# A change to a kernel

A Trainium2 kernel in Tile. Each change is traced through the code before it is run; then its result is given, and at the end why.

## The inputs

From the reference program:

~~~python
D_MODEL = 1024
BATCH = 1
SEQ = 1024
DEPTH = 2
DEC_BATCH = 1
DEC_SEQ = 512
PAST_LEN = 128
GRID_W = 64
BLOCK = 128
EPS = 1e-6
ROPE_THETA = 10000.0
A_HEADS = 8
A_KV_HEADS = 2
A_HEAD_DIM = 64
A_GROUP = A_HEADS // A_KV_HEADS
A_WIDTH = A_HEADS * A_HEAD_DIM
A_KV_WIDTH = A_KV_HEADS * A_HEAD_DIM
B_HEADS = 4
B_KEY_DIM = 64
B_VAL_DIM = 128
RET_CHUNK = 128
B_QK_WIDTH = B_HEADS * B_KEY_DIM
B_V_WIDTH = B_HEADS * B_VAL_DIM
C_HEADS = 16
C_KV_HEADS = 2
C_HEAD_DIM = 64
C_GROUP = C_HEADS // C_KV_HEADS
C_WIDTH = C_HEADS * C_HEAD_DIM
C_KV_WIDTH = C_KV_HEADS * C_HEAD_DIM
WINDOW = 128
REL_BUCKETS = 32
REL_MAX_DIST = 128
AB_SPLITS = [A_WIDTH, A_KV_WIDTH, A_KV_WIDTH, A_WIDTH, B_QK_WIDTH, B_QK_WIDTH, B_V_WIDTH, B_V_WIDTH]
AB_IN = sum(AB_SPLITS)
AB_OUT = A_WIDTH + B_V_WIDTH
C_IN = 2 * C_WIDTH + 2 * C_KV_WIDTH
C_OUT = C_WIDTH
N_EVEN = (DEPTH + 1) // 2
N_ODD = DEPTH // 2
kernel_name = 'hybrid_axial_retention_window_encoder'
F32 = jnp.float32
def setup_inputs(seed: int = 0) -> dict:
    key = jax.random.key(seed)
    ks = jax.random.split(key, 12)
    nrm = jax.random.normal
    base_decay = np.log(-np.log(1.0 - 2.0 ** (-5.0 - np.arange(B_HEADS)))).astype(np.float32)
    return {
        'x_prompt': nrm(ks[0], (BATCH, SEQ, D_MODEL), F32),
        'x_sample': nrm(ks[1], (DEC_BATCH, DEC_SEQ, D_MODEL), F32),
        'norm_g': 1.0 + 0.02 * nrm(ks[2], (DEPTH, D_MODEL), F32),
        'w_in_ab': nrm(ks[3], (N_EVEN, D_MODEL, AB_IN), F32) * (D_MODEL ** -0.5),
        'qk_norm_a': 1.0 + 0.02 * nrm(ks[4], (N_EVEN, 2, A_HEAD_DIM), F32),
        'ret_decay': jnp.asarray(base_decay) + 0.05 * nrm(ks[5], (N_EVEN, 2, B_HEADS), F32),
        'w_out_ab': nrm(ks[6], (N_EVEN, AB_OUT, D_MODEL), F32) * (AB_OUT ** -0.5),
        'w_in_c': nrm(ks[7], (N_ODD, D_MODEL, C_IN), F32) * (D_MODEL ** -0.5),
        'sink_c': 0.5 * nrm(ks[8], (N_ODD, C_HEADS), F32),
        'w_out_c': nrm(ks[9], (N_ODD, C_OUT, D_MODEL), F32) * (C_OUT ** -0.5),
        'rel_bias': 0.5 * nrm(ks[10], (REL_BUCKETS, C_HEADS), F32),
        'final_norm': 1.0 + 0.02 * nrm(ks[11], (D_MODEL,), F32),
    }
def setup_inputs(seed=0):
    import zlib
    import numpy as np
    out = dict(_drawn_inputs(seed))
    spreads = {}
    factors = {'norm_g': 3.317, 'qk_norm_a': 8.0, 'sink_c': 64.0, 'final_norm': 8.002}
    for name, (base, spread) in spreads.items():
        noise = np.random.default_rng([zlib.crc32(name.encode()), seed]).standard_normal(out[name].shape)
        drawn = base * np.exp(spread * noise) if base else spread * noise
        out[name] = __import__('jax').numpy.asarray(drawn.astype(out[name].dtype))
    for name, factor in factors.items():
        out[name] = (out[name] * factor).astype(out[name].dtype)
    return out
~~~

## The kernel

This version passes the check below. Parts that the changes do not touch are left out, as marked.

~~~python
import numpy as np
import concourse.bass as bass
import concourse.tile as tile
from concourse import mybir
from concourse.masks import make_identity
from concourse._compat import with_exitstack
F32 = mybir.dt.float32
F32R = mybir.dt.float32r
AF = mybir.ActivationFunctionType
ALU = mybir.AluOpType
AX = mybir.AxisListType
PSUM = bass.MemoryType.PSUM
DRAM = bass.MemoryType.DRAM
P = 128
D = 1024
KT = D // P
NB = 12
SEQS = ((0, 8), (8, 12))
NG = 3
GB = 4
CW = 256
ORDER = (2, 0, 1)
BLOCKS = tuple(t * GB + j for t in ORDER for j in range(GB))
PAIRS = tuple(b // 2 for b in BLOCKS[::2])
EPS = 1e-6
PRE_A = 23
POST_A = 2
LAG_B = 4
RATE_C, RATE_T = 3.40, 3.40
NEG = -1e30
@with_exitstack
def trunk_kernel(ctx, tc, x, xT, wab, woab, wc, woc, gT, qkg, ret, sink, relb, fng,
                 ropeA, ropeB, dist, kdist, qdist, onehot, wmask, out_p0, out_p1, out_s):
    nc = tc.nc
    dma = nc.sync.dma_start
    const = ctx.enter_context(tc.tile_pool(name="const", bufs=1))
    xp = ctx.enter_context(tc.tile_pool(name="xp", bufs=1))
    wp = ctx.enter_context(tc.tile_pool(name="wp", bufs=1))
    st = ctx.enter_context(tc.tile_pool(name="st", bufs=1))
    wk = ctx.enter_context(tc.tile_pool(name="wk", bufs=1))
    pp = ctx.enter_context(tc.tile_pool(name="pp", bufs=1, space=PSUM))
    dr = ctx.enter_context(tc.tile_pool(name="dr", bufs=1, space=DRAM))
    BUFS = dict(E=12, S4=3, S2=3, H=4, Q=8, T=2, O=2)
    SIZE = dict(E=512, S4=1024, S2=512, H=512, Q=512, T=512, O=512)
    def buf(tag, name, n=None, dt=F32):
        t = wk.tile([P, SIZE[tag]], dt, tag=tag, name=name, bufs=BUFS[tag])
        return t if n is None else t[:, :n]
    def ps_s(name):
        return pp.tile([P, 512], F32, tag="s", name=name, bufs=5)
    def ps_t(name):
        return pp.tile([P, 512], F32, tag="s", name=name, bufs=5)
    ring = dict(all=[0, 1, 2], fill=[0, 1, 2], out=[0, 1, 2], i=0)
    def ps_p(name, use="fill"):
        free = ring[use]
        ring["i"] = next(i % 3 for i in range(ring["i"] + 1, ring["i"] + 4) if i % 3 in free)
        return pp.tile([P, 512], F32, tag=f"pj{ring['i']}", name=name, bufs=1)
    def ps_any(name):
        return ps_p(name, "all")
    def small(name, n, bufs=2):
        return st.tile([P, n], F32, tag=name, name=name, bufs=bufs)
    order = mybir.DependencyInfo(mybir.DependencyClass.NoSync, mybir.DependencyReason.DATA)
    pace = dict(after=None, marks=[], lag=5)
    def mark(i):
        pace["marks"].append(i.ins.name)
    def paced(fn):
        m = pace["marks"]
        pace["after"] = m[-1 - pace["lag"]] if len(m) > pace["lag"] else None
        fn()
        pace["after"] = None
    def mm(ps, lhsT, rhs, start, stop):
        i = nc.tensor.matmul(ps, lhsT=lhsT, rhs=rhs, start=start, stop=stop)
        if pace["after"] is not None:
            tc.add_manual_dep(i.ins, pace["after"], order, reason="a filler keeps to its place in the pipeline")
            pace["after"] = None
        return i
    def bcast(ap, n):
        return bass.AP(ap.tensor, ap.offset, [[0, P], [1, n]])
    def rstd_of(ss, n, width, r=None):
        ms = small("ms", 8, 3)[:, :width]
        nc.vector.tensor_scalar(ms, ss, 1.0 / n, EPS, ALU.mult, ALU.add)
        if r is None:
            r = small("rstd", 8, 4)[:, :width]
        nc.gpsimd.tensor_tensor(r, ms, nhalf[:, :width], ALU.pow)
        return r
    def scale_pool(o, i, s):
        nc.gpsimd.tensor_scalar(o, i, s, 1.0, ALU.mult, ALU.mult)
    def split(hi, lo, src, scale, pool=False):
        if scale is None:
            nc.scalar.activation(hi, src, AF.Copy)
            nc.vector.tensor_tensor(lo, src, hi.bitcast(F32), ALU.subtract)
        else:
            if pool:
                scale_pool(hi, src, scale)
            else:
                nc.scalar.activation(hi, src, AF.Copy, scale=scale)
            nc.vector.scalar_tensor_tensor(lo, src, scale, hi.bitcast(F32), ALU.mult, ALU.subtract)
    X = {}
    def new_x(k, t):
        for s in "hl":
            X[s, k, t] = xp.tile([P, 512], F32R, tag=f"x{s}{k}{t}", name=f"x{s}{k}{t}")
    def split_x(src, k, t, scale, pool=False):
        new_x(k, t)
        split(X["h", k, t], X["l", k, t], src, scale, pool)
    def load_w(arr, c, tag, lo=None, hook=None, ks=range(KT)):
        ts = {}
        for i in (k // 2 for k in ks[::2]):
            raw = wp.tile([P, 2 * CW], F32, tag="wraw", name="wraw", bufs=2)
            dma(out=raw, in_=arr[c, :, 2 * i:2 * i + 2, :].rearrange("p k n -> p (k n)"))
            w = wp.tile([P, 2, 2 * CW], F32R, tag=tag, name=tag, bufs=4)
            nc.gpsimd.tensor_scalar(w[:, 0, :], raw, 1.0, 1.0, ALU.mult, ALU.mult)
            (lo or nc.gpsimd).tensor_tensor(w[:, 1, :], raw, w[:, 0, :].bitcast(F32), ALU.subtract)
            ts[i] = w
            if hook is not None:
                hook(i)
        def get(s, k, a=0, n=CW):
            o = (k % 2) * CW + a
            return ts[k // 2][:, s, o:o + n]
        return get
    def proj_tm_k(ps, w, b, k, ks=range(KT)):
        t, o = b // GB, (b % GB) * P
        xh, xl = X["h", k, t][:, o:o + P], X["l", k, t][:, o:o + P]
        mm(ps, xh, w(0, k), k == ks[0], False)
        mm(ps, xh, w(1, k), False, False)
        mm(ps, xl, w(0, k), False, k == ks[-1])
    def proj_tm(ps, w, b, ks=range(KT)):
        for k in ks:
            proj_tm_k(ps, w, b, k, ks)
    def proj_pair(w, b, name):
        ps = ps_any(name)
        for j in range(2):
            proj_tm(ps[:, j * CW:(j + 1) * CW], w, b + j)
        return ps
    def proj_fm_k(ps, w, a, t, k, ks=range(KT)):
        mm(ps, w(0, k, a, P), X["h", k, t], k == ks[0], False)
        mm(ps, w(0, k, a, P), X["l", k, t], False, False)
        mm(ps, w(1, k, a, P), X["h", k, t], False, k == ks[-1])
    def transpose(o, i):
        return nc.tensor.transpose(o, i, ident)
    def sumsq(src, acc):
        junk = buf("O", "junk", src.shape[-1])
        nc.scalar.activation(junk, src, AF.Square, accum_out=acc)
    def block_rstd(parts, r=None):
        ss = small("ss", 4, 4)[:, :len(parts)]
        for i, p in enumerate(parts):
            sumsq(p, ss[:, i:i + 1])
        tot = small("ssum", 1, 4)
        nc.vector.tensor_reduce(tot, ss, AX.X, ALU.add)
        return rstd_of(tot, D, 1, r)
    def to_x(blocks, t, layer):
        for k in range(KT):
            ps = ps_t("trx")
            for j in range(GB):
                transpose(ps[:, j * P:(j + 1) * P], blocks[j][k // 4][:, (k % 4) * P:(k % 4 + 1) * P])
            split_x(ps, k, t, g_sb[:, layer * KT + k:layer * KT + k + 1])
    def load_block(src, name, tag="E"):
        hs = []
        for i in range(2):
            h = buf(tag, f"{name}{i}")
            dma(out=h, in_=src[:, i * 512:(i + 1) * 512])
            hs.append(h)
        return hs
    def gate_pieces(w, j, k, t, gd, scale):
        ps = ps_p("psg")
        for kk in range(KT):
            proj_fm_k(ps, w, j * P, t, kk)
            if kk < KT - 1:
                yield
        with tc.high_priority():
            if scale is None:
                th = z = buf("T", "th")
                src = ps
            else:
                src = z = buf("T", "gz")
                nc.vector.tensor_tensor(z, ps, scale(t), ALU.mult)
                th = buf("T", "th")
            nc.scalar.activation(th, src, AF.Tanh, scale=0.5)
            if scale is None:
                nc.vector.scalar_tensor_tensor(z, th, 1.0, src, ALU.add, ALU.mult)
            else:
                nc.gpsimd.tensor_scalar(th, th, 1.0, 1.0, ALU.add, ALU.mult)
                nc.gpsimd.tensor_tensor(z, th, z, ALU.mult)
            dma(out=gd[k][t], in_=z)
        yield
    def gate_stream(warr, c0, gd, scale=None):
        for c in range(4):
            w = load_w(warr, c0 + c, "wg")
            for t in ORDER:
                for j in range(2):
                    yield from gate_pieces(w, j, 2 * c + j, t, gd, scale)
    class Fill:
        def __init__(self, gen, rate):
            self.gens, self.rate, self.acc = [gen], rate, 0.0
        def step(self):
            self.acc += self.rate
            while self.acc >= 1.0:
                self.acc -= 1.0
                paced(self.one)
        def one(self):
            while self.gens:
                try:
                    return next(self.gens[0])
                except StopIteration:
                    self.gens.pop(0)
        def rest(self):
            while self.gens:
                self.one()
    def stage(name):
        s = wp.tile([P, 2, 2 * CW], F32R, tag="wg", name=name, bufs=4)
        return s[:, 0, :].bitcast(F32), s[:, 1, :].bitcast(F32)
    def mix_fm(t, ks, od, gd):
        for k in ks:
            o, g = stage("mo")
            dma(out=o, in_=od[k][t])
            dma(out=g, in_=gd[k][t])
            nc.gpsimd.tensor_tensor(o, o, g, ALU.mult)
            split_x(o, k, t, 0.5)
            yield
    def out_proj_fm(t, warr, ks, res, dst, finish, prev, lo):
        acc = buf("T", "acc")
        for c in range(4):
            w = load_w(warr, c, "w", lo, None, ks)
            for a in range(2):
                k = 2 * c + a
                y, sq = stage("y")
                dma(out=y, in_=res(k))
                ps = ps_p("pso")
                for kk in ks:
                    proj_fm_k(ps, w, a * P, t, kk, ks)
                    if kk != ks[-1]:
                        yield
                for side in ahead[:1] + (prev or []):
                    next(side, None)
                nc.vector.tensor_tensor(y, ps, y, ALU.add)
                dma(out=dst[k][t], in_=y)
                nc.scalar.activation(sq if k else acc, y, AF.Square)
                if k:
                    nc.gpsimd.tensor_tensor(acc, acc, sq, ALU.add)
                yield
        dg, one = stage("dg")
        nc.gpsimd.memset(one[:, :P], 1.0)
        ps = ps_s("ssq")
        for j in range(GB):
            mm(ps[:, j:j + 1], acc[:, j * P:(j + 1) * P], one[:, 0:1], True, True)
        r = rstd_of(ps[:, :GB], D, GB)
        ps = ps_s("R")
        for j in range(GB):
            nc.vector.tensor_scalar(dg[:, j * P:(j + 1) * P], ident, r[:, j:j + 1], None, ALU.mult)
            mm(ps[:, j * P:(j + 1) * P], one[:, :P], dg[:, j * P:(j + 1) * P], True, True)
        rb = buf("T", "rb")
        nc.scalar.activation(rb, ps, AF.Copy)
        yield
        def fin():
            for k in range(KT):
                y = stage("yn")[0] if prev is None else buf("Q", "yn")
                dma(out=y, in_=dst[k][t])
                finish(t, k, y, rb)
                yield
        if prev is None:
            late.append(fin())
        else:
            yield from fin()
    late, ahead = [], []
    def drain(gens):
        while gens:
            for _ in gens.pop():
                pass
    def out_proj(t, warr, ks, res, finish):
        x1 = [load_block(res(t * GB + j), "xr") for j in range(GB)]
        for c in range(4):
            with tc.high_priority():
                w = load_w(warr, c, "wg" if c % 2 else "w", nc.vector, None, ks)
            for j in range(GB):
                ps = ps_any("pso")[:, :CW]
                proj_tm(ps, w, t * GB + j, ks)
                sl = x1[j][c // 2][:, (c % 2) * CW:(c % 2 + 1) * CW]
                with tc.high_priority():
                    nc.vector.tensor_tensor(sl, ps, sl, ALU.add)
        finish(t, x1)
    def scratch(name):
        return [[dr.tile([P, 512], F32, name=f"{name}{k}{t}")[:] for t in range(NG)] for k in range(KT)]
    o_ab, g_ab, o_c, g_c = scratch("oab"), scratch("gab"), scratch("oc"), scratch("gc")
    x1_d = {b: dr.tile([P, D], F32, name=f"x1d{b}")[:] for b in range(GB, 2 * GB)}
    x1T_d, x2T_d = scratch("x1T"), scratch("x2T")
    q_d = [[dr.tile([P, 512], F32, name=f"qd{g}_{b}")[:] for b in range(NB)] for g in range(2)]
    brow_d = dr.tile([16, 512], F32, name="browd")[:]
    btab_d = dr.tile([16, P, 512], F32, name="btabd")[:]
    sp_d = {(n, g, i): dr.tile([P, 1024 if i == 0 else 512], F32, name=f"sp{n}{g}{i}")[:]
            for n in ("ak", "av", "ch", "cl", "cv") for g in range(2) for i in range(2)}
    ident = const.tile([P, P], F32, name="ident")
    make_identity(nc, ident)
    nhalf = const.tile([P, 8], F32, name="nhalf")
    nc.vector.memset(nhalf, -0.5)
    g_sb = const.tile([P, 3 * KT], F32, name="g_sb")
    lg = const.tile([P, 8], F32, name="lg")
    kdec = const.tile([P, 8], F32, name="kdec")
    cdec = const.tile([P, 8], F32, name="cdec")
    sink_s = const.tile([P, 16], F32, name="sink_s")
    rs = const.tile([P, NB], F32, name="rs")
    nc.vector.memset(rs, 0.0)
    def load_xt(t, k):
        xt = buf("Q", "xt")
        dma(out=xt, in_=xT[k][:, t * 512:(t + 1) * 512])
        split_x(xt, k, t, g_sb[:, k:k + 1], t > 0)
    def block_stats(t):
        for b in range(t * GB, t * GB + GB):
            block_rstd(load_block(x[b], "xb", "H"), rs[:, b:b + 1])
    dma(out=g_sb, in_=gT)
    nc.scalar.activation(rs, rs, AF.Tanh)
    wkv = load_w(wab, 4, "w", None, lambda i: [load_xt(0, k) for k in ((0, 1), (2, 3, 4, 5), (6, 7), ())[i]])
    for t in range(1, NG):
        for k in range(KT):
            load_xt(t, k)
    wq0 = load_w(wab, 5, "wg")
    def rope_table(i):
        tab = buf("S4", "tab").rearrange("p (f b d) -> p f b d", f=2, b=8)
        dma(out=tab, in_=ropeA)
        qk = buf("E", "qkg_s", 128)
        dma(out=qk, in_=bcast(qkg[i:i + 1], 128))
        if i == 0:
            nc.vector.tensor_scalar(qk, qk, 0.125, None, ALU.mult)
        for f in range(2):
            nc.vector.tensor_tensor(tab[:, f], tab[:, f], qk[:, f * 64:f * 64 + 64].unsqueeze(1)
                                    .to_broadcast([P, 8, 64]), ALU.mult)
        return tab
    def rope_norm(z, tb, nh, pos, tab, outs):
        tb = tb.rearrange("p (b h d) -> p b h d", b=2, h=nh)
        nc.scalar.activation(tb, z, AF.Square)
        ss = small("ssa", 8)[:, :2 * nh]
        nc.vector.tensor_reduce(ss.rearrange("p (b h) -> p b h", b=2), tb, AX.X, ALU.add)
        r = rstd_of(ss, 64, 2 * nh).rearrange("p (b h) -> p b h", b=2)
        nc.vector.tensor_tensor(z, z, r.unsqueeze(3).to_broadcast([P, 2, nh, 64]), ALU.mult)
        cosb, sinb = tab[:, 0, pos:pos + 2, :], tab[:, 1, pos:pos + 2, :]
        for f in range(2):
            nc.gpsimd.tensor_tensor(
                tb[:, :, :, f * 32:f * 32 + 32], z[:, :, :, (1 - f) * 32:(2 - f) * 32],
                sinb[:, :, f * 32:f * 32 + 32].unsqueeze(2).to_broadcast([P, 2, nh, 32]), ALU.mult)
        nc.vector.tensor_tensor(z, z, cosb.unsqueeze(2).to_broadcast([P, 2, nh, 64]), ALU.mult)
        for j in range(2):
            for o in outs(j):
                nc.vector.tensor_tensor(o, z[:, j], tb[:, j], ALU.add)
    def seq_tiles(dt, *names):
        return [[buf("S4", n + "0", None, dt), buf("S2", n + "1", None, dt)] for n in names]
    def at(pair, b):
        return pair[0][:, b * P:(b + 1) * P] if b < 8 else pair[1][:, (b - 8) * P:(b - 7) * P]
    def group(pair, t):
        return pair[0][:, t * 512:(t + 1) * 512] if t < 2 else pair[1]
    def spill(pair, name):
        for i in range(2):
            dma(out=sp_d[name, 1, i], in_=pair[i].bitcast(F32))
    def unspill(pair, name, i):
        nc.gpsimd.dma_start(out=pair[i], in_=sp_d[name, 1, i])
    kv_raw = []
    for p in range(NB // 2):
# ... lines 354 to 357 left out
        nc.scalar.activation(z, ps, AF.Copy)
        kv_raw.append(z.rearrange("p (b s h d) -> p b s h d", b=2, s=2, h=2))
        if p % 2:
            block_stats(p // 2)
    rq, rk = rope_table(0), rope_table(1)
    ws = [load_w(wab, 0, "w")]
    def q_pieces_a(g, w, tab, filler):
        for p in PAIRS if filler else range(NB // 2):
            b = 2 * p
            ps = (ps_p if filler else ps_any)("psq")
            for j in range(2):
                for k in range(KT):
                    proj_tm_k(ps[:, j * CW:(j + 1) * CW], w, b + j, k)
                    if k % 2 and (j, k) != (1, KT - 1):
                        yield
            z, tb = stage("zq") if filler else (buf("E", "zq"), buf("H", "tbq"))
            for j in range(2):
                nc.scalar.activation(z[:, j * CW:(j + 1) * CW], ps[:, j * CW:(j + 1) * CW], AF.Copy,
                                     scale=rs[:, b + j:b + j + 1])
            qd = [buf("Q", "qdw").rearrange("p (h c d) -> p h c d", h=4, c=2) for _ in range(2)]
            rope_norm(z.rearrange("p (b h d) -> p b h d", b=2, h=4), tb, 4, b % 8, tab,
                      lambda j: [qd[j][:, :, c, :] for c in range(2)])
            for j in range(2):
                dma(out=q_d[g][b + j], in_=qd[j].rearrange("p h c d -> p (h c d)"))
            yield
    def kv_pair(p):
        z = kv_raw[p]
        for j in range(2):
            nc.scalar.activation(z[:, j], z[:, j], AF.Copy, scale=rs[:, 2 * p + j:2 * p + j + 1])
        k = z[:, :, 0]
        rope_norm(k, buf("H", "tbk", 256), 2, (2 * p) % 8, rk, lambda j: [k[:, j]])
    def kv_group(t):
        for i in range(2):
            kk, vv = (buf("Q", n, None, F32R) for n in ("ks", "vs"))
            pt = ps_t("ptk")
            for j in range(GB):
# ... lines 394 to 397 left out
                nc.vector.tensor_tensor(vb[:, 64:128], z[:, 1, i, :], vb[:, 0:64].bitcast(F32), ALU.subtract)
            split(kk[0:64], kk[64:128], pt[0:64], None)
            for n, v in (("ak", kk), ("av", vv)):
                dma(out=group((sp_d[n, i, 0], sp_d[n, i, 1]), t), in_=v.bitcast(F32))
    dma(out=lg, in_=bcast(ret, 8))
# ... lines 403 to 405 left out
    dma(out=kd_s, in_=kdist)
# ... lines 407 to 409 left out
    dma(out=sink_s, in_=bcast(sink, 16))
    dist_s = buf("T", "dist_s", 256).rearrange("p (a i) -> p a i", a=2)
    dma(out=dist_s, in_=dist)
    qd_s = buf("T", "qd_s", 256).rearrange("p (a i) -> p a i", a=2)
    dma(out=qd_s, in_=qdist)
# ... lines 415 to 427 left out
    dma(out=ropeb, in_=ropeB)
# ... lines 429 to 432 left out
    def v4(t):
        return t.rearrange("p (b i) -> p b i", b=GB)
    def b_proj(w, b0):
        zs = []
        for j in range(0, GB, 2):
            ps = proj_pair(w, b0 + j, "psb")
            z = buf("E", "z")
            for i in range(2):
                nc.scalar.activation(z[:, i * CW:(i + 1) * CW], ps[:, i * CW:(i + 1) * CW], AF.Copy,
                                     scale=rs[:, b0 + j + i:b0 + j + i + 1])
            zs.append(z.rearrange("p (b d) -> p b d", b=2))
        return zs
    bmarks = []
    def retention(h, w, b0, b1):
# ... lines 447 to 452 left out
        tiles = []
        for i0 in parts:
# ... lines 455 to 485 left out
            for j in range(GB):
                mm(kvs[i0 // GB][:, j, :], kfb[:, j, :], vs[j], True, True)
                i = mm(pss[:, j, :], kT[:, j, :], qT[:, j, :], True, True)
            bmarks.append(i.ins.name)
            sT = v4(buf("E", "sT"))
            nc.vector.scalar_tensor_tensor(sT, pss, 0.125, mrel[:, h].unsqueeze(1).to_broadcast([P, GB, P]),
                                           ALU.mult, ALU.mult)
            tiles.append((vs, qfb, sT))
        return lambda: retain(h, b0, n, parts, tiles, stt, kvs)
    def retain(h, b0, n, parts, tiles, stt, kvs):
        for i in range(n - 1):
# ... lines 497 to 520 left out
    def bias_table():
        oh = buf("H", "oh")
        dma(out=oh[:32], in_=onehot)
        rb = buf("H", "rb", 16)
        dma(out=rb[:32], in_=relb)
        wm = buf("H", "wm")
        dma(out=wm[:16], in_=wmask)
        pb = ps_s("pb")
        mm(pb[:16], rb[:32], oh[:32], True, True)
        nc.vector.tensor_tensor(wm[:16], pb[:16], wm[:16], ALU.add)
        dma(out=brow_d, in_=wm[:16])
        dma(out=btab_d, in_=bass.AP(brow_d.tensor, brow_d.offset, [[512, 16], [0, P], [1, 512]]))
    tail = lambda: None
    for h in range(4):
        w = ws[h]
        if h < 3:
            ws.append(load_w(wab, h + 1, "w" if h % 2 else "wg"))
        for (b0, b1) in SEQS:
            tail, last = retention(h, w, b0, b1), tail
            last()
    class Back:
        def __init__(self, eget, n, vget, od, k0, t, j, gd):
            self.n, self.eget, self.vget, self.od, self.k0, self.t, self.j = n, eget, vget, od, k0, t, j
            self.e, self.gd = {}, gd
            self.po = None
        def T(self, kb):
            pt = ps_t("pte")
            for h in range(4):
                i = transpose(pt[:, h * P:(h + 1) * P], self.eget(h, kb))
            mark(i)
            self.e[kb] = eh, el = buf("H", "eh", None, F32R), buf("H", "el", None, F32R)
            split(eh, el, pt, None)
        def PV(self, kb):
            if kb == 0:
                self.po = ps_p("po", "out")
            po = self.po
            eh, el = self.e[kb]
            mm(po, self.vget(kb), eh, kb == 0, False)
            mm(po, self.vget(kb), el, False, kb == self.n - 1)
            if kb < self.n - 1:
                return
            with tc.high_priority():
                self.evac(po)
        def evac(self, po):
            lo = buf("O", "olo")[:64].rearrange("p (h q) -> p h q", h=4)
            nc.scalar.activation(lo, po[64:128].rearrange("p (h q) -> p h q", h=4), AF.Copy)
            oT = buf("O", "oT", 256).rearrange("p (a q) -> p a q", a=2)
            pov = po[0:64].rearrange("p (a c q) -> p a c q", a=2, c=2)
            lov = lo.rearrange("p (a c) q -> p a c q", c=2)
            for c in range(2):
                nc.vector.tensor_tensor(oT[64 * c:64 * c + 64], pov[:, :, c, :], lov[:, :, c, :], ALU.add)
            if self.gd is not None:
                return self.mix(oT)
            for a in range(2):
                dma(out=self.od[self.k0 + a][self.t][:, self.j * P:(self.j + 1) * P], in_=oT[:, a, :])
        def mix(self, oT):
            g = buf("Q", "gq", 256).rearrange("p (a q) -> p a q", a=2)
            sl = slice(self.j * P, (self.j + 1) * P)
            for a in range(2):
                dma(out=g[:, a, :], in_=self.gd[self.k0 + a][self.t][:, sl])
            nc.gpsimd.tensor_tensor(oT, oT, g, ALU.mult)
            for a in range(2):
                k = self.k0 + a
                if self.j == 0:
                    new_x(k, self.t)
                split(X["h", k, self.t][:, sl], X["l", k, self.t][:, sl], oT[:, a, :], 0.5)
    def pipeline(units, prep, front, cap, frees, rate, fill, hook, before=None):
        n = len(units)
        st_ = dict(u=0, gen=None, live=0)
        ctxs, backs, pend = {0: prep(units[0])}, {}, []
        def advance():
            u = st_["u"]
            if u >= n:
                return False
            if st_["gen"] is None:
                st_["gen"] = front(units[u], ctxs.pop(u))
                if u + 1 < n:
                    ctxs[u + 1] = prep(units[u + 1])
                st_["need"] = next(st_["gen"])
            if st_["live"] + st_["need"] > cap:
                return False
            st_["live"] += st_["need"]
            try:
                st_["need"] = next(st_["gen"])
            except StopIteration as e:
                backs[u] = e.value
                st_["u"], st_["gen"] = u + 1, None
            return True
        credit = 0.0
        for u in range(n):
            while u not in backs:
                advance()
                if before is not None and backs:
                    before()
                    before = None
            back = backs.pop(u)
            for kb in range(back.n):
                back.T(kb)
                st_["live"] -= frees(kb, back.n)
                credit = min(credit + rate(back.n), 4.0)
                while credit >= 1.0 and advance():
                    credit -= 1.0
                fill.step()
                for f in pend:
                    f()
                pend = [lambda bk=back, kb=kb: bk.PV(kb)]
                if kb == 0:
                    hook(units[u])
        for f in pend:
            f()
    def prep_a(u):
        g, b = u
        qd = buf("Q", "qd")
        dma(out=qd, in_=q_d[g][b])
        pt = ps_t("ptq")
        for h in range(4):
            transpose(pt[:, h * P:(h + 1) * P], qd[:, h * P:(h + 1) * P])
        qh, ql = buf("Q", "qh", None, F32R), buf("Q", "ql", None, F32R)
        split(qh, ql, pt, None)
        return qh, ql
    R = []
    def rbuild():
        R.extend((buf("S4", "R0"), buf("S2", "R1")))
        ones = buf("H", "ones", P)
        nc.vector.memset(ones, 1.0)
        for t in range(NG):
            ps = ps_s("R")
            dg = buf("T", "dg")
            for j in range(GB):
                b = t * GB + j
                nc.vector.tensor_scalar(dg[:, j * P:(j + 1) * P], ident, rs[:, b:b + 1], None, ALU.mult)
                mm(ps[:, j * P:(j + 1) * P], ones, dg[:, j * P:(j + 1) * P], True, True)
            nc.scalar.activation(group(R, t), ps, AF.Copy)
    def fill_a():
        yield from q_pieces_a(1, load_w(wab, 6, "w"), rq1, True)
        rbuild()
        bias_table()
        yield from gate_stream(wab, 7, g_ab, lambda t: group(R, t))
    kv_a = {}
    def load_a(name, g, b):
        i = 0 if b < 8 else 1
        if (name, g, i) not in kv_a:
            kv_a[name, g, i] = buf(("S4", "S2")[i], name, None, F32R)
            nc.gpsimd.dma_start(out=kv_a[name, g, i], in_=sp_d[name, g, i])
        return kv_a[name, g, i]
    def front_a(u, ctx):
        g, b = u
        qh, ql = ctx
        t, j = b // GB, b % GB
        s0, s1 = (0, 8) if b < 8 else (8, 12)
        nh = (s1 - s0) // GB
        K = load_a("ak", g, b)
        nm, rl = small("nm", 4), small("rl", 4)
        l = small("l", 8).rearrange("p (h c) -> p h c", h=4)
        es = []
        for h in range(4):
            yield nh
            ss = []
            nm2 = small("nm2", 2, 4)
            for c in range(nh):
                kk = K[:, c * 512:(c + 1) * 512]
                s = ps_s("s")
                mm(s, qh[:, h * P:(h + 1) * P], kk, True, False)
                mm(s, ql[:, h * P:(h + 1) * P], kk, False, True)
                nc.vector.tensor_reduce(nm2[:, c:c + 1] if nh == 2 else nm[:, h:h + 1], s, AX.X, ALU.max, negate=True)
                ss.append(s)
                if c < nh - 1:
                    yield 0
            if nh == 2:
                nc.vector.tensor_tensor(nm[:, h:h + 1], nm2[:, 0:1], nm2[:, 1:2], ALU.min)
            eh = [buf("E", "e") for c in range(nh)]
            for c in range(nh):
                nc.scalar.activation(eh[c], ss[c], AF.Exp, bias=nm[:, h:h + 1], accum_out=l[:, h, c:c + 1])
            if nh == 2:
                nc.vector.tensor_tensor(rl[:, h:h + 1], l[:, h, 0:1], l[:, h, 1:2], ALU.add)
                nc.vector.reciprocal(rl[:, h:h + 1], rl[:, h:h + 1])
            else:
                nc.vector.reciprocal(rl[:, h:h + 1], l[:, h, 0:1])
            for c in range(nh):
                scale_pool(eh[c], eh[c], rl[:, h:h + 1])
            es.append(eh)
        return Back(lambda h, kb: es[h][kb // 4][:, (kb % 4) * P:(kb % 4 + 1) * P], s1 - s0,
                    lambda kb: load_a("av", g, b)[:, kb * P:(kb + 1) * P], o_ab, 2 * g, t, j,
                    g_ab if g == 1 and t < 2 else None)
    def fin_fm(t, k, y, rb):
        nc.gpsimd.tensor_tensor(y, y, rb, ALU.mult)
        split_x(y, k, t, g_sb[:, KT + k:KT + k + 1])
    KS_A = (0, 1, 4, 5, 6, 7, 2, 3)
    def hook_a(u):
        g, b = u
        if g == 1 and b in (BLOCKS[GB], BLOCKS[2 * GB]):
            t = 2 if b == BLOCKS[GB] else 0
            if t == 2:
                late.clear()
                fill.rest()
                fill.rate = 2.00
            drain(ahead)
            if t:
                drain([mix_fm(t, KS_A, o_ab, g_ab)])
            ahead.append(mix_fm(0 if t else 1, KS_A[:6], o_ab, g_ab))
            fill.gens.append(out_proj_fm(t, woab, KS_A, lambda k: xT[k][:, t * 512:(t + 1) * 512], x1T_d, fin_fm,
                                         None if t else late, None))
    rq1 = rope_table(0)
    ring.update(fill=[0, 1], out=[2])
    fill = Fill(fill_a(), 240 / 110.0)
    def begin():
        for _ in range(PRE_A):
            fill.one()
        tail()
        for _ in range(POST_A):
            fill.one()
    pipeline([(g, b) for g in range(2) for b in BLOCKS], prep_a, front_a, BUFS["E"],
             lambda kb, n: 4 if kb % 4 == 3 else 0, lambda n: 2.0, fill, hook_a, begin)
    drain(ahead)
    fill.rest()
    ring.update(fill=[0, 1, 2], out=[0, 1, 2])
    def fin_ab(t, x1):
        for j, hs in enumerate(x1):
            for i in range(2):
                dma(out=x1_d[t * GB + j][:, i * 512:(i + 1) * 512], in_=hs[i])
            r = block_rstd([hs[0], hs[1][:, :CW], hs[1][:, CW:]])
            for h in hs:
                scale_pool(h, h, r)
        to_x(x1, t, 1)
    out_proj(1, woab, KS_A, lambda b: x[b], fin_ab)
    wkv = load_w(wc, 0, "w")
    kd_raw = {}
    for p in PAIRS:
        ps = proj_pair(wkv, 2 * p, "pskv").rearrange("p (b c) -> p b c", b=2)
        kd = buf("E", "kd").rearrange("p (b h c d) -> p b h c d", b=2, h=2, c=2)
        vr = buf("Q", "vr", 256).rearrange("p (b h d) -> p b h d", b=2, h=2)
        for j in range(2):
            nc.scalar.activation(kd[:, j], ps[:, j, 0:128].rearrange("p (h d) -> p h d", h=2).unsqueeze(2)
                                 .to_broadcast([P, 2, 2, 64]), AF.Copy)
        nc.scalar.activation(vr.rearrange("p b h d -> p b (h d)"), ps[:, :, 128:256], AF.Copy)
        kd_raw[p] = kd, vr
    for i in (1, 0):
        KH, KL, V = seq_tiles(F32R, "KH", "KL", "V")
        for t in ORDER:
            pt = ps_t("ptk")
            for j in range(GB):
                b = t * GB + j
                kd, vr = kd_raw[b // 2]
                transpose(pt[:, j * P:(j + 1) * P], kd[:, b % 2, i].rearrange("p c d -> p (c d)"))
                vb = at(V, b)
                nc.scalar.activation(vb[:, 0:64], vr[:, b % 2, i, :], AF.Copy)
                nc.vector.tensor_tensor(vb[:, 64:128], vr[:, b % 2, i, :], vb[:, 0:64].bitcast(F32), ALU.subtract)
            split(group(KH, t), group(KL, t), pt, None)
        if i == 1:
            spill(KH, "ch")
            spill(KL, "cl")
            spill(V, "cv")
    def q_pieces(w, j, t, qst):
        ps = ps_p("psq")
        for k in range(KT):
            proj_fm_k(ps, w, j * P, t, k)
            if k < KT - 1:
                yield
        for e in range(2):
            r0, r1 = 64 * e, 64 - 64 * e
            q = qst[2 * j + e]
            split(q[r0:r0 + 64], q[r1:r1 + 64], ps[r0:r0 + 64], 0.125)
        yield
    k_c, v_c = {0: (KH, KL)}, {0: (V,)}
    qs = {}
    bias_c = {}
    class FillC:
        def __init__(self):
            self.gates, self.cur, self.acc, self.more = gate_stream(wc, 5, g_c), iter(()), 0.0, []
        def fill_set(self, n):
            if n < 4 * NG:
                c, t = n // NG, ORDER[n % NG]
                if n % NG == 0:
                    self.w = load_w(wc, 1 + c, "w")
                qs[n] = [buf("Q", f"qs{h}", None, F32R) for h in range(4)]
            for j in range(2):
                if n < 4 * NG:
                    yield from q_pieces(self.w, j, t, qs[n])
                if n > 0:
                    for _ in range(9):
                        if next(self.gates, self) is not self:
                            yield
        def start(self, n):
            for _ in self.cur:
                pass
            self.cur = self.fill_set(n)
            self.rate = RATE_C if n < 11 else RATE_T
        def step(self):
            self.acc += self.rate
            while self.acc >= 1.0:
                self.acc -= 1.0
                paced(self.one)
        def one(self):
            if next(self.cur, self) is self:
                while self.more and next(self.more[0], self) is self:
                    self.more.pop(0)
        def rest(self):
            for _ in self.cur:
                pass
            while self.more:
                self.one()
    fillc = FillC()
    fillc.start(0)
    def prep_c(u):
        pass
    def load_bias(c):
        if c not in bias_c:
            bias_c[c] = [buf("E", "bias", 384) for h in range(4)]
            for h in range(4):
                dma(out=bias_c[c][h], in_=bass.AP(btab_d.tensor, btab_d.offset + (4 * c + h) * P * 512 + 127,
                                                  [[511, P], [1, 384]]))
    def load_c(c, names, out):
        if c // 2 not in out:
            out[c // 2] = seq_tiles(F32R, *names)
            for i in range(2):
                for pair, n in zip(out[c // 2], names):
                    unspill(pair, n, i)
        return out[c // 2]
    def vget_c(c, kb):
        return at(load_c(c, ("cv",), v_c)[0], kb)
    def front_c(u, ctx):
        c, b = u
        t, j = b // GB, b % GB
        if j == 0:
            fillc.start(c * NG + ORDER.index(t) + 1)
        load_bias(c)
        KH, KL = load_c(c, ("ch", "cl"), k_c)
        bias = bias_c[c]
        s0, s1 = (0, 8) if b < 8 else (8, 12)
        k0, k1 = max(b - 1, s0), min(b + 2, s1)
        nk = (k1 - k0) * P
        bo = (k0 - b + 1) * P
        mx, nm, l, se, rl = (small(n, 8 if n == "l" else 4) for n in ("mx", "nm", "l", "se", "rl"))
        yield 4
        es = [buf("E", "ec", 384) for h in range(4)]
        i = 0 if b < 8 else 1
        rr = slice((k0 - 8 * i) * P, (k1 - 8 * i) * P)
        for h in range(4):
            s = ps_s("sc")[:, :nk]
            q = qs[c * NG + ORDER.index(t)][h][:, j * P:(j + 1) * P]
            mm(s, q, KH[i][:, rr], True, False)
            mm(s, q, KL[i][:, rr], False, True)
            nc.vector.tensor_tensor_reduce(es[h][:, :nk], s, bias[h][:, bo:bo + nk], 1.0,
                                           sink_s[:, 4 * c + h:4 * c + h + 1], ALU.add, ALU.max, mx[:, h:h + 1])
            if h % 2:
                p = slice(h - 1, h + 1)
                nc.vector.tensor_scalar(nm[:, p], mx[:, p], -1.0, None, ALU.mult)
                for a in (h - 1, h):
                    nc.scalar.activation(es[a][:, :nk], es[a][:, :nk], AF.Exp, bias=nm[:, a:a + 1],
                                         accum_out=l[:, a:a + 1])
                nc.vector.tensor_tensor(se[:, p], sink_s[:, 4 * c + h - 1:4 * c + h + 1], nm[:, p], ALU.add)
                nc.scalar.activation(se[:, p], se[:, p], AF.Exp)
                nc.vector.tensor_tensor(l[:, p], l[:, p], se[:, p], ALU.add)
                nc.vector.reciprocal(rl[:, p], l[:, p])
                for a in (h - 1, h):
                    scale_pool(es[a][:, :nk], es[a][:, :nk], rl[:, a:a + 1])
            if h < 3:
                yield 0
        return Back(lambda h, kb: es[h][:, kb * P:(kb + 1) * P], k1 - k0, lambda kb: vget_c(c, k0 + kb), o_c, 2 * c, t, j,
                    g_c if (c, t) == (3, 1) else None)
    def fin_out(t, k, y, rb):
        nc.vector.scalar_tensor_tensor(y, y, g_sb[:, 2 * KT + k:2 * KT + k + 1], rb, ALU.mult, ALU.mult)
        dma(out=(out_p0, None, out_s)[t][k], in_=y)
    KS_C = tuple(range(KT))
    def hook_c(u):
        c, b = u
        if c == 3 and b in (BLOCKS[GB], BLOCKS[2 * GB]):
            t = 2 if b == BLOCKS[GB] else 0
            for _ in fillc.gates:
                pass
            if t == 2:
                late.clear()
            drain(ahead)
            drain([mix_fm(t, KS_C if t else KS_C[6:], o_c, g_c)])
            ahead.append(mix_fm(0 if t else 1, KS_C[:6], o_c, g_c))
            fillc.more.append(out_proj_fm(t, woc, KS_C, lambda k: x1T_d[k][t], x2T_d, fin_out, None if t else late, nc.vector))
    pipeline([(c, b) for c in range(4) for b in BLOCKS], prep_c, front_c, BUFS["E"] - 4,
             lambda kb, n: 4 if kb == n - 1 else 0, lambda n: 3.5, fillc, hook_c)
    drain(ahead)
    fillc.rest()
    fn = buf("S4", "fn")
    dma(out=fn, in_=bcast(fng, D))
    def fin_c(t, x2):
        for j, hs in enumerate(x2):
            r = block_rstd([hs[0], hs[1][:, :CW], hs[1][:, CW:]])
            nc.gpsimd.tensor_tensor(hs[0], hs[0], fn[:, :512], ALU.mult)
            nc.vector.scalar_tensor_tensor(hs[1], hs[1], r, fn[:, 512:], ALU.mult, ALU.mult)
            nc.scalar.activation(hs[0], hs[0], AF.Copy, scale=r)
            for i, h in enumerate(hs):
                dma(out=out_p1[j][:, i * 512:(i + 1) * 512], in_=h)
    out_proj(1, woc, KS_C, lambda b: x1_d[b], fin_c)
def _constants():
    perm = np.concatenate([np.arange(0, 64, 2), np.arange(1, 64, 2)])
    f16 = (10000.0 ** (-np.arange(16) / 16)).astype(np.float32)
    f32 = (10000.0 ** (-np.arange(32) / 32)).astype(np.float32)
    pos = np.arange(1024)
    angA = np.concatenate([(pos // 64).astype(np.float32)[:, None] * f16,
                           (pos % 64).astype(np.float32)[:, None] * f16], axis=1)
    angB = pos.astype(np.float32)[:, None] * f32
    def table(a):
        a = a.astype(np.float64)
        c, s = np.cos(a), np.sin(a)
        t = np.stack([np.concatenate([c, c], 1), np.concatenate([-s, s], 1)]).astype(np.float32)
        return np.ascontiguousarray(t.reshape(2, 8, P, 64).transpose(2, 0, 1, 3))
    i = np.arange(P)
    dist = np.stack([np.maximum(i[None, :] - i[:, None], 0), np.maximum(i[:, None] - i[None, :], 0)], 1)
    kdist = np.stack([127 - i] * 4 + [i] * 4, 1)
    qdist = np.broadcast_to(np.stack([i + 1, P - i]), (P, 2, P))
    rel = np.arange(512) - 255
    ret = (rel > 0).astype(np.int32) * 16
    d = np.abs(rel)
    large = 8 + (np.log(np.maximum(d, 1) / 8) / np.log(128 / 8) * 8).astype(np.int32)
    bucket = ret + np.where(d < 8, d, np.minimum(large, 15))
    onehot = (bucket[None, :] == np.arange(32)[:, None])
    wmask = np.broadcast_to(np.where(d <= 128, 0.0, NEG), (16, 512))
    f = lambda a: np.ascontiguousarray(a.astype(np.float32))
    return perm, dict(ropeA=table(angA), ropeB=table(angB), dist=f(dist), kdist=f(kdist), qdist=f(qdist),
                      onehot=f(onehot), wmask=f(wmask))
def _chunks(w, cols):
    w = w[:, cols] if cols is not None else w
    n = w.shape[1] // CW
    return np.ascontiguousarray(w.reshape(KT, P, n, CW).transpose(2, 1, 0, 3))
def kernel(x_prompt, x_sample, norm_g, w_in_ab, qk_norm_a, ret_decay, w_out_ab, w_in_c, sink_c, w_out_c,
           rel_bias, final_norm):
    import concourse.bacc as bacc
    from concourse.bass_utils import run_bass_kernel_spmd
    A = np.asarray
    perm, consts = _constants()
    r = np.arange
    qa, ka, va, ga, qb, kb, vb, gb = 0, 512, 640, 768, 1280, 1536, 1792, 2304
    cols = []
    for h in range(4):
        cols += [qb + 64 * h + perm, kb + 64 * h + perm, vb + 128 * h + r(128)]
    cols += [ka + perm, ka + 64 + perm, va + r(128)]
    for h in range(8):
        cols.append(qa + 64 * h + perm)
    cols += [ga + r(512), gb + r(512)]
    cols = np.concatenate(cols)
# ... lines 959 to 962 left out
    inputs = dict(
# ... lines 964 to 967 left out
        wc=_chunks(A(w_in_c)[0], colc),
        woc=_chunks(A(w_out_c)[0], None),
        gT=np.ascontiguousarray(np.concatenate([A(norm_g), A(final_norm).reshape(1, D)]).reshape(3, KT, P)
                                .transpose(2, 0, 1).reshape(P, 3 * KT)),
# ... lines 972 to 980 left out
    for name in ["x", "xT", "wab", "woab", "wc", "woc", "gT", "qkg", "ret", "sink", "relb", "fng",
# ... lines 982 to 984 left out
        args.append(nc.dram_tensor(f"in_{name}", a.shape, mybir.dt.from_np(a.dtype), kind="ExternalInput").ap())
    for n, shape in (("out_p0", (KT, P, 512)), ("out_p1", (GB, P, D)), ("out_s", (KT, P, 512))):
        args.append(nc.dram_tensor(n, shape, F32, kind="ExternalOutput").ap())
    with tile.TileContext(nc, schedule_with_timeline_sim=True) as tc:
        trunk_kernel(tc, *args)
    res = run_bass_kernel_spmd(nc, [arrays], core_ids=[0])
    y = res.results[0]
    p0, s_ = (y[n].reshape(D, 512).T for n in ("out_p0", "out_s"))
    return np.concatenate([p0, y["out_p1"].reshape(512, D)])[None], np.ascontiguousarray(s_)[None]
~~~

## The check

Each version is built for the chip and then run in the instruction-level simulator with its race detector on. The run must end, and the outputs must be finite and agree with the reference within bounds. A version can fail by a data race, a semaphore race, a deadlock, NaN or inf, wrong values, a read of memory that it has not written, or a refusal by the build. The simulator fills memory that was never written with NaN and refuses most reads of bytes that still belong to an earlier tile. Tile gives a tile its slot at its first write; tiles of one tag take their slots in the order in which the code first writes them, while other ready work may be reordered; a deadlock over slots is found when the kernel is built. The race detector takes semaphore waits and drains, with what follows from them, as order. Queue order serves between TensorE's matmuls and transposes, except in the row-tile case below; on another engine it does not order a compute instruction's write after an earlier compute instruction's read, whatever the distance. It also counts as data races, when nothing orders them, two engines on one PSUM bank and 32-partition quadrant, reads included; two matmuls from different row tiles of one tiling mode into one bank and quadrant; and two Pool instructions in which different Q7 cores both read or both write the same 16 partitions, the cores being counted from each operand's start partition. A wait on an engine's compute instruction covers its earlier compute instructions. Most reads of SBUF or PSUM bytes last written under another tensor's name are refused, padding included.

## Change 1, to the kernel above

~~~diff
--- before.py
+++ after.py
@@ -215,23 +215,32 @@
             nc.gpsimd.tensor_tensor(o, o, g, ALU.mult)
             split_x(o, k, t, 0.5)
             yield
-    def out_proj_fm(t, warr, ks, res, dst, finish, prev, lo):
+    def spare_y(u, k, name):
+        kk, s = home[k // 2], "hl"[k % 2]
+        return xp.tile([P, 512], F32R, tag=f"x{s}{kk}{u}", name=name).bitcast(F32)
+    home = []
+    def out_proj_fm(t, warr, ks, res, dst, finish, prev, lo, u=None):
         acc = buf("T", "acc")
+        ys = []
         for c in range(4):
             w = load_w(warr, c, "w", lo, None, ks)
             for a in range(2):
                 k = 2 * c + a
                 y, sq = stage("y")
+                if u is not None:
+                    y = spare_y(u, k, "yk")
+                ys.append(y)
                 dma(out=y, in_=res(k))
                 ps = ps_p("pso")
                 for kk in ks:
                     proj_fm_k(ps, w, a * P, t, kk, ks)
                     if kk != ks[-1]:
                         yield
-                for side in ahead[:1] + (prev or []):
+                for side in 2 * (prev or []) + ahead[:1]:
                     next(side, None)
                 nc.vector.tensor_tensor(y, ps, y, ALU.add)
-                dma(out=dst[k][t], in_=y)
+                if dst is not None:
+                    dma(out=dst[k][t], in_=y)
                 nc.scalar.activation(sq if k else acc, y, AF.Square)
                 if k:
                     nc.gpsimd.tensor_tensor(acc, acc, sq, ALU.add)
@@ -251,8 +260,11 @@
         yield
         def fin():
             for k in range(KT):
-                y = stage("yn")[0] if prev is None else buf("Q", "yn")
-                dma(out=y, in_=dst[k][t])
+                if u is not None:
+                    y = ys[k]
+                else:
+                    y = buf("Q", "yn")
+                    dma(out=y, in_=dst[k][t])
                 finish(t, k, y, rb)
                 yield
         if prev is None:
@@ -280,7 +292,7 @@
         return [[dr.tile([P, 512], F32, name=f"{name}{k}{t}")[:] for t in range(NG)] for k in range(KT)]
     o_ab, g_ab, o_c, g_c = scratch("oab"), scratch("gab"), scratch("oc"), scratch("gc")
     x1_d = {b: dr.tile([P, D], F32, name=f"x1d{b}")[:] for b in range(GB, 2 * GB)}
-    x1T_d, x2T_d = scratch("x1T"), scratch("x2T")
+    x1T_d = scratch("x1T")
     q_d = [[dr.tile([P, 512], F32, name=f"qd{g}_{b}")[:] for b in range(NB)] for g in range(2)]
     brow_d = dr.tile([16, 512], F32, name="browd")[:]
     btab_d = dr.tile([16, P, 512], F32, name="btabd")[:]
@@ -706,6 +718,7 @@
         nc.gpsimd.tensor_tensor(y, y, rb, ALU.mult)
         split_x(y, k, t, g_sb[:, KT + k:KT + k + 1])
     KS_A = (0, 1, 4, 5, 6, 7, 2, 3)
+    home[:] = KS_A[:4]
     def hook_a(u):
         g, b = u
         if g == 1 and b in (BLOCKS[GB], BLOCKS[2 * GB]):
@@ -719,7 +732,7 @@
                 drain([mix_fm(t, KS_A, o_ab, g_ab)])
             ahead.append(mix_fm(0 if t else 1, KS_A[:6], o_ab, g_ab))
             fill.gens.append(out_proj_fm(t, woab, KS_A, lambda k: xT[k][:, t * 512:(t + 1) * 512], x1T_d, fin_fm,
-                                         None if t else late, None))
+                                         None if t else late, None, 1 if t else None))
     rq1 = rope_table(0)
     ring.update(fill=[0, 1], out=[2])
     fill = Fill(fill_a(), 240 / 110.0)
@@ -882,6 +895,7 @@
         nc.vector.scalar_tensor_tensor(y, y, g_sb[:, 2 * KT + k:2 * KT + k + 1], rb, ALU.mult, ALU.mult)
         dma(out=(out_p0, None, out_s)[t][k], in_=y)
     KS_C = tuple(range(KT))
+    home[:] = KS_C[:4]
     def hook_c(u):
         c, b = u
         if c == 3 and b in (BLOCKS[GB], BLOCKS[2 * GB]):
@@ -893,7 +907,8 @@
             drain(ahead)
             drain([mix_fm(t, KS_C if t else KS_C[6:], o_c, g_c)])
             ahead.append(mix_fm(0 if t else 1, KS_C[:6], o_c, g_c))
-            fillc.more.append(out_proj_fm(t, woc, KS_C, lambda k: x1T_d[k][t], x2T_d, fin_out, None if t else late, nc.vector))
+            fillc.more.append(out_proj_fm(t, woc, KS_C, lambda k: x1T_d[k][t], None, fin_out, None if t else late,
+                                          nc.vector, 1 if t else 2))
     pipeline([(c, b) for c in range(4) for b in BLOCKS], prep_c, front_c, BUFS["E"] - 4,
              lambda kb, n: 4 if kb == n - 1 else 0, lambda n: 3.5, fillc, hook_c)
     drain(ahead)
~~~

### Trace

1. The diff, hunk by hunk.
- `spare_y(u, k, name)` takes a tile of pool `xp` under tag `x{s}{kk}{u}` (one slot each, F32R 512, bitcast to F32). `home` is a list filled later.
- `out_proj_fm` gains `u`. With `u` set, `y` comes from `spare_y` and is kept in `ys`; `stage("y")` (tag `wg`, 4 slots) then supplies only `sq`.
- The side loop becomes `2 * (prev or []) + ahead[:1]`. The store to `dst` is skipped if `dst` is None.
- `fin` reads `ys[k]` directly when `u` is set, otherwise a `Q` tile loaded from `dst`.
- `x2T_d` goes.
- Layer A: `home = (0, 1, 4, 5)`, `u = 1` for t=2, None for t=0.
- Layer C: `home = (0, 1, 2, 3)`, `u = 1` for t=2, `u = 2` for t=0, `dst` None.

2. Operand legality and names. `.bitcast(F32)` on a whole F32R tile is the form `split` uses on `hi`. Every `ys[k]` is written whole by `dma(out=y, in_=res(k))` before the add reads it, and `fin` reads the same tile object. For k=0 with `u` set, `sq` is not written because the Square goes to `acc`, so that `wg` tile is never touched and takes no slot. Tag sizes do not change, so no space sum is needed. For `dst is None`, both C calls set `u`, so the `dst[k][t]` load in `fin` is not reached.

3. Layer A, t=2: are the borrowed `x..1` slots free? `hook_a` runs `fill.rest()` first, so every gate and q projection that reads the old X of t=1 is already in the code. `Back.mix` creates new X tiles of t=1 for k=2,3 only, and `home` omits 2 and 3. The first write of `ys[k]` therefore waits only for earlier readers.

4. Layer A: can `mix_fm(1, ...)`, queued in `ahead` by the t=0 hook, ask for those slots before `fin` has read `ys`? It would if the t=2 generator still had side calls left. The hooks come at kb=0 of units b=0 and b=4. Between them come 7 + 24 + 1 = 32 fill steps at rate 2.00, so 64 calls of `one`. The generator yields 8 times per k, hence 64 calls carry it through k=7's closing yield. All eight side calls have advanced `mix_fm(0)`. The margin is exact but sufficient.

5. Layer A, t=0 trips. At k=0 the side loop advances `fin` twice (`ys[0]`, `ys[1]`, tags xh01, xl01) and then `mix_fm(1)` once, whose `new_x(0, 1)` takes those tags. At k=1 the pair is xh11, xl11 against X 1. At k=2 and k=3 it is `home[2]=4`, `home[3]=5` against `KS_A[2]=4`, `KS_A[3]=5`. Reads precede each reuse. From the t=0 hook to the end of the pipeline there are 31 steps, 62 calls: one for the ssq part, 61 for t=0, so the sides through k=6 are done before `drain(ahead)`. This layer closes.

6. Layer C, t=2: old readers of X t=1. `FillC.one` advances `more` only after `cur` is exhausted, and `fill_set(11)`, as far as printed, holds the last q projections on t=1. Gates are exhausted in `hook_c`. `Back.mix` for (3, 1) uses k=6,7, outside `home`. The borrowed slots are free at the first write.

7. Layer C: the same question as step 4. Is the t=2 generator past its side calls when the t=0 hook queues `mix_fm(1, KS_C[:6])`? `front_c` gives n=2 for b=0 and n=3 for b=1,2,3. Steps after the hook at (3,0) kb 0: one in unit 0, nine in units 1 to 3, one at unit 4 kb 0, so 11. At rate 3.40 that is 37.4, at most 38 calls, fewer if `cur` still has pieces. `hook_c` has no call that finishes `more`. The generator needs 64 calls; side calls fall on calls 8, 16, 24, 32, 40 and so on. At most k=0..3 are behind it, and at least k=4..7 are still to come.

8. What those remaining trips do. The t=0 hook drains `mix_fm(0)` and leaves `ahead = [mix_fm(1, (0,...,5))]`. For t=2, `prev` is None, so the side loop is only `ahead[:1]`:
- k=4 runs mix piece 0: stage `mo`, then `new_x(0, 1)` on tags xh01 and xl01.
- k=5, 6, 7 run pieces 1, 2, 3 on the tags of X 1, 2, 3 of t=1.

Tags xh01 and xl01 still belong to `ys[0]` and `ys[1]` of this same t=2 call; `ys[2..7]` hold the other three pairs. Their last readers are in `fin`, which is appended to `late` only after the k loop and first advanced in the t=0 generator.

9. Could the scheduler reorder `fin` ahead of the blocked X writes? `fin_out` needs `rb`, and `rb` needs `ps` "R", which needs `dg` and `one` from `stage("dg")`, tag `wg` with 4 slots. Tiles of that tag are first written in code order. The four `mo` tiles of pieces 0 to 3 come before `dg`. Each is released only after its `split_x` has read `o`, and that split writes X 0..3 of t=1, waiting on `ys`. So four live `mo` tiles fill all four `wg` slots. `dg` needs a fifth; in fact the `sq` tile of k=7, written after piece 3, already lacks one.

The cycle: `mo` release → X write → `ys` release → `fin` → `rb` → `dg` slot (and `acc` through `sq`) → `mo` release. Reordering other ready work cannot break it. If `cur` delays the generator, more pieces of `mix_fm(1)` precede `fin`, through the later side calls or `drain(ahead)` after the pipeline, so the cycle stays.

10. Layer C, t=0 with `u=2`: `ys` takes tags x..2, k 0..3, after the t=2 matmuls on X t=2 have been written in the code, and nothing later makes new X tiles of t=2. No further fault appears there. The in-place multiplies in `fin` follow the Square and store reads of the same tile, which Tile orders with semaphores.

11. Weighing: layer A holds by an exact count of 64. Layer C has only about 38 calls between its hooks, so the mix for t=1 claims slots whose occupants are read later, and the four `wg` slots close the loop. This follows from the printed counts on any schedule and would be found over slots at build. No race or wrong value would be met before it. The forecast is a deadlock.

Verdict before the run: it deadlocks (chance of passing: 4 in 100).

### Result

The version deadlocked.

~~~text
DeadlockException: Deadlock detected!
Tile xh01_16794 (needed by I-16796, InstActivation from kernel.py::95) is waiting for a slot of tag 'xh01' (without tag= or offset=, a tile's tag is its name) of pool 'xp' (bufs=1); all of that tag's slots are held by yk_16200.
Tile xh11_16911 (needed by I-16913, InstActivation from kernel.py::95) is waiting for a slot of tag 'xh11' (without tag= or offset=, a tile's tag is its name) of pool 'xp' (bufs=1); all of that tag's slots are held by yk_16449.
Tile xh21_17005 (needed by I-17007, InstActivation from kernel.py::95) is waiting for a slot of tag 'xh21' (without tag= or offset=, a tile's tag is its name) of pool 'xp' (bufs=1); all of that tag's slots are held by yk_16647.
Tile y_17024 (needed by I-17096, InstActivation from kernel.py::244) is waiting for a slot of tag 'wg' of pool 'wp' (bufs=4); all of that tag's slots are held by mo_16790, mo_16907, mo_17001, mo_17087.
Tile xh31_17091 (needed by I-17093, InstActivation from kernel.py::95) is waiting for a slot of tag 'xh31' (without tag= or offset=, a tile's tag is its name) of pool 'xp' (bufs=1); all of that tag's slots are held by yk_16939.
Tile wraw_17688 (needed by I-17689, InstDMACopy from kernel.py::108) is waiting for a slot of tag 'wraw' (without tag= or offset=, a tile's tag is its name) of pool 'wp' (bufs=2); all of that tag's slots are held by wraw_17678, wraw_17683.
If the tiles on a line above must be live at the same time, raise bufs= for their tag or give some of them another tag.
  line 1003, in kernel: with tile.TileContext(nc, schedule_with_timeline_sim=True) as tc:
~~~

## Trying a fix

Steps 7 to 9 found it: yk_16200, yk_16449, yk_16647 and yk_16939 hold xh01 to xh31, and mo_16790, mo_16907, mo_17001 and mo_17087 fill 'wg'. The repair finishes the t=2 generator in hook_c before mix_fm(1) is queued.

~~~diff
--- before.py
+++ after.py
@@ -905,4 +905,6 @@
             if t == 2:
                 late.clear()
+            else:
+                fillc.rest()
             drain(ahead)
             drain([mix_fm(t, KS_C if t else KS_C[6:], o_c, g_c)])
~~~

At the t=0 hook the t=2 generator now ends with its sides on mix_fm(0), and late holds fin. Each t=0 side reads two ys tiles before one mix piece reuses their tags. After the hook come 2 + 3 + 3 + 2 = 10 steps, at least 33 calls, and the k=3 side is call 32, so drain(ahead) meets only pieces outside home. That margin is narrow. The burst starts with no po open in the code; some scheduling risk remains. Chance of passing: 88 in 100.

The patched version passed the check.

The run confirms that no slot cycle is left and that the outputs hold; the patched version was not run on a chip. The patch cures the fault and keeps the parked `ys`. It gives up the pacing of the t=2 call's last 26 or more calls, which the code now writes in one burst at the hook. Layer A's exact 64 calls and the 33 against 32 before the last `drain(ahead)` stay count-bound; finishing the generators explicitly there would be sturdier.

## Why change 1 failed

The rule, from the setup's terms and the message: tiles of one tag take their slots in the code order of first writes and free them only after the last use, so, when no other slot of its tag can come free, a claimant must not come into the code before a reader that its own progress holds up. Before the change these lines were safe because `y` went out to `x2T_d` and came back for `fin`, so it held no X slot while the mix for t=1 claimed them.

On a chip. The build stops while the instructions are being ordered, so no program exists and nothing reaches a chip.

The trace in hindsight. Steps 7 to 9 decided it, with the right cause. Recounted: 1 + 9 + 1 = 11 steps at 3.40 make 37.4, at most 38 calls; the ids bear out that k=0 to 3 lay behind. Step 4's 7 + 24 + 1 = 32 steps and 64 calls hold, as do step 5's 31 steps and 62 calls; no layer A tile is named in the message. Step 10's view of the t=0 call with `u=2` agrees with the patched version, which leaves that call as it was and passes. Its "store reads" hold only in layer A: in layer C `dst` is None, so the Square, and no store, reads `y` between the add and the multiply in `fin`. None of the deciding steps leaned on a left-out line.

To carry over. When a change parks live data in slots that a side generator later claims, count the calls between hooks in each layer, and check whether a list read at each trip can already hold the claimant before the parked data's last reader is written, the final drains included.
